# A change to a kernel

A Trainium2 kernel in raw Bass. Each change is traced through the code before it is run; then its result is given, and at the end why.

## The inputs

From the reference program:

~~~python
D_MODEL = 1024
BATCH = 1
SEQ = 256
DEPTH = 2
LRU_WIDTH = 512
LRU_BLOCKS = 8
LRU_BLOCK = LRU_WIDTH // LRU_BLOCKS
LRU_C = 8.0
CONV_WIDTH = 4
RWKV_HEADS = 8
RWKV_HEAD = 64
RWKV_WIDTH = RWKV_HEADS * RWKV_HEAD
W_LORA = 64
A_LORA = 64
G_LORA = 128
LN_X_EPS = 1e-5 * RWKV_HEAD
MLSTM_HEADS = 8
MLSTM_HEAD = 128
MLSTM_WIDTH = MLSTM_HEADS * MLSTM_HEAD
MLSTM_CHUNK = 128
D_FF = 2816
N_EXPERTS = 8
TOP_K = 2
EXPERT_BLOCK = 256
RMS_EPS = 1e-6
EVEN_IN = 2 * LRU_WIDTH + 3 * RWKV_WIDTH + W_LORA + A_LORA + G_LORA
ODD_IN = 2 * MLSTM_WIDTH + 2 * MLSTM_HEADS
kernel_name = 'hybrid_rglru_rwkv7_mlstm_moe'
~~~

The reference program's inputs, by name, type and shape:

~~~text
x: float32 [1, 256, 1024]
l0_norm_mix: float32 [1024]
l0_w_in: float32 [1024, 2816]
l0_conv_w: float32 [4, 512]
l0_conv_b: float32 [512]
l0_gate_a_w: float32 [8, 64, 64]
l0_gate_a_b: float32 [512]
l0_gate_x_w: float32 [8, 64, 64]
l0_gate_x_b: float32 [512]
l0_lru_lambda: float32 [512]
l0_shift_mu: float32 [1792]
l0_w0: float32 [512]
l0_w_up: float32 [64, 512]
l0_a0: float32 [512]
l0_a_up: float32 [64, 512]
l0_g_up: float32 [128, 512]
l0_k_k: float32 [512]
l0_k_a: float32 [512]
l0_r_k: float32 [8, 64]
l0_ln_x_w: float32 [512]
l0_ln_x_b: float32 [512]
l0_w_out: float32 [1024, 1024]
l0_norm_ffn: float32 [1024]
l0_ffn_w1: float32 [1024, 2816]
l0_ffn_w3: float32 [1024, 2816]
l0_ffn_w2: float32 [2816, 1024]
l1_norm_mix: float32 [1024]
l1_w_in: float32 [1024, 2064]
l1_conv_w: float32 [4, 1024]
l1_conv_b: float32 [1024]
l1_wq: float32 [8, 128, 128]
l1_wk: float32 [8, 128, 128]
l1_wv: float32 [8, 128, 128]
l1_ig_b: float32 [8]
l1_fg_b: float32 [8]
l1_mh_norm_w: float32 [1024]
l1_w_out: float32 [1024, 1024]
l1_norm_ffn: float32 [1024]
l1_router: float32 [1024, 8]
l1_moe_w1: float32 [8, 1024, 2816]
l1_moe_w3: float32 [8, 1024, 2816]
l1_moe_w2: float32 [8, 2816, 1024]
final_norm: float32 [1024]
~~~

## The kernel

This version passes the check below. Parts that the changes do not touch are left out, as marked.

~~~python
from contextlib import ExitStack
import numpy as np
import concourse.bass as bass
from concourse import mybir
ALU = mybir.AluOpType
ACT = mybir.ActivationFunctionType
AX = mybir.AxisListType
F32 = mybir.dt.float32
I32 = mybir.dt.int32
U32 = mybir.dt.uint32
U8 = mybir.dt.uint8
P = 128
T = 256
D = 1024
KD = D // P
CH = T // P
# ... lines 17 to 20 left out
E = 8
# ... lines 22 to 26 left out
SLOTS = 96
PASSES = -(-T // SLOTS)
HALF = F // 2
QN = HALF // 4
NB = QN // 32
STAGES = 2 * E
UNITS = STAGES * KD
# ... lines 34 to 40 stand in the diff
                  ("l0_gate_x_b", 4), ("l0_lru_lambda", 4), ("l0_shift_mu", 14), ("l0_w0", 4),
                  ("l0_a0", 4), ("l0_k_k", 4), ("l0_k_a", 4), ("l0_r_k", 4), ("l0_ln_x_w", 4),
                  ("l0_ln_x_b", 4), ("l0_norm_ffn", 8), ("l1_norm_mix", 8), ("l1_conv_w", 32),
                  ("l1_conv_b", 8), ("l1_mh_norm_w", 8), ("l1_norm_ffn", 8), ("moe_norm", 8)]:
    VECS[_name] = NV
    NV += _n
EPS, MEAN_D, ONES, BLK, IDENT, BLKM, SU, FLOOR, IOTA, ROWS = [2 * (i > 0) + P * (i - (i > 0)) for i in range(10)]
# ... lines 48 to 54 stand in the diff
    c = np.zeros((P, NCONST), np.float32)
    c[:, IDENT:IDENT + P] = s == t
# ... lines 57 to 59 left out
    c[:, BLKM:BLKM + P] = (s // HD == t // HD) / HD
    c[:, SU:SU + P] = s < t
# ... lines 62 to 67 stand in the diff
    c[:, TOK], c[:, TOK + 1] = p + 1, p + 1 + P
    c[:, QUARTER], c[:, SIDE] = p // 32, p // 64
# ... lines 70 to 85 left out
def hybrid_rglru_rwkv7_mlstm_moe(nc, A, out):
    ctx = ExitStack()
    with ctx:
        def sb(name, shape, dt=F32):
            return ctx.enter_context(nc.sbuf_tensor(name, shape, dt))
        def sem(name):
            return ctx.enter_context(nc.semaphore(name))
        REG = RS * D
        W = sb("W", [P, 3 * REG])
        RA, RB, RC = 0, REG, 2 * REG
# ... lines 96 to 98 left out
        S = sb("S", [P, SN])
        cf = sb("cf", [P, NCONST])
        lm = sb("lm", [P, 2 * L], U8)
        vec = sb("vec", [P, NV])
        misc = sb("misc", [P, 96])
        rs = sb("rs", [P, T])
        ps = ctx.enter_context(nc.psum_tensor("ps", [P, 8, 512], F32))
# ... lines 106 to 112 left out
        def con(at, rows=slice(0, P), n=P):
            return cf[rows, at:at + n]
        WIN_BLOCKS = [(20, 2), (12, 2), (14, 2), (8, 4), (0, 4), (16, 4), (4, 4)]
        win = []
        at = RA
# ... lines 118 to 126 left out
        at = 0
# ... lines 128 to 193 left out
        at = 0
# ... lines 195 to 213 left out
        at = 0
        xg = view(S, take(E * KD * SLOTS), "p (e k s) -> p e k s", e=E, k=KD, s=SLOTS)
# ... lines 216 to 218 left out
        hidT = view(S, at0, "p (b t n) -> p b t n", b=2, t=3, n=QN)
        OHg = view(S, at0, "p (e c s) -> p e c s", e=E, c=CH, s=P)
        SG = view(S, take(E * T), "p (e t) -> p e t", e=E, t=T)
        OH = view(S, take(CH * E * SLOTS), "p (c e s) -> p c e s", c=CH, e=E, s=SLOTS)
        xtok = xn[:, :, :].rearrange("p (c k) t -> p c (k t)", c=CH)
# ... lines 224 to 226 left out
        landed, turned = SG[:, 0:3, :].rearrange("p e t -> p (e t)"), SG[:, 3:6, :].rearrange("p e t -> p (e t)")
        yback = view(S, 0, "p (a c n) -> p a c n", a=2, c=CH, n=D)
        UN = 2 * 4 * QN
        w13 = [view(W, UN * i, "p (w q n) -> p w q n", w=2, q=4, n=QN) for i in range(USLOTS)]
        at1 = UN * USLOTS
        w2t = [W[:, at1 + D * i:at1 + D * (i + 1)] for i in range(DSLOTS)]
        at1 += D * DSLOTS
        ye = W[:, at1:at1 + D]
        rt = W[:, at1 + D:at1 + D + 128].rearrange("p (n e) -> p n e", n=16)
# ... lines 236 to 241 left out
        junk = hidT[:, :, :, :].rearrange("p b t n -> p (b t n)")[:, 0:2048].rearrange("p (c n) -> p c n", c=4)
        vrow, tok4 = misc[:, 0:24], misc[:, 24:48]
        v6, t6, t7 = misc[:, 48:56], misc[:, 56:64], misc[:, 64:72]
        zero = S[:, 11584:11584 + D]
        gb = sb("gb", [8, 2])
# ... lines 247 to 252 stand in the diff
        x_rows = nc.dram_tensor("x_rows", (T + 1, D), F32, kind="Internal").ap()
        in_x, in_con, in_late = sem("in_x"), sem("in_con"), sem("in_late")
        in_d = [sem(f"in_d{i}") for i in range(DSLOTS)]
        in_win = in_d[0:7]
        in_wo0 = sem("in_wo0")
        in_u = [sem(f"in_u{i}") for i in range(USLOTS)]
        in_w1, in_w3, in_w2 = in_u[0:3], in_u[3:6], in_u[6:9]
        U_BASE, D_BASE = 2, 1
        in_xm, in_z, in_qkv, in_wo1, in_rt, in_wrt = sem("in_xm"), sem("in_z"), sem("in_qkv"), sem("in_wo1"), sem("in_rt"), sem("in_wrt")
        stored = sem("stored")
        in_x2, in_win2, in_small0 = in_xm, in_z, in_wo1
        in_m, IM0 = in_con, 32
        dve_seq, act_seq, pool_seq = sem("dve_seq"), sem("act_seq"), sem("pool_seq")
        sq_done, mean_done, root_done, xn_done = sem("sq_done"), sem("mean_done"), sem("root_done"), sem("xn_done")
        zeroed, sum_done = sem("zeroed"), sem("sum_done")
        proj, part, mixed, lgact = sem("proj"), sem("part"), sem("mixed"), sem("lgact")
        omm_done, lora_act, kk_sq, kk_sum, kk_root, kk_ready = [sem(n) for n in
            ("omm_done", "lora_act", "kk_sq", "kk_sum", "kk_root", "kk_ready")]
        z_done, sg_done, am_done, a_done, g_done, g_out, cum_done, e_done = [sem(n) for n in
            ("z_done", "sg_done", "am_done", "a_done", "g_done", "g_out", "cum_done", "e_done")]
        lam_exp, sp4_done, lgelu = sem("lam_exp"), sem("sp4_done"), sem("lgelu")
        conv0, lgate, lgate_out, lth, lroot, y_lru = [sem(n) for n in
            ("conv0", "lgate", "lgate_out", "lth", "lroot", "y_lru")]
        ops_done, tr_done, tr_out, pair_done, pair_out, xt_init, m_raw, low_done, scaled = [sem(n) for n in
            ("ops_done", "tr_done", "tr_out", "pair_done", "pair_out", "xt_init", "m_raw", "low_done", "scaled")]
        bonus_out = sem("bonus_out")
        zmm, zcp, xmm, xcp = sem("zmm"), sem("zcp"), sem("xmm"), sem("xcp")
        nv_done, nv_out, u_done, u_out, st_done, st_out, y_done, y_out = [sem(n) for n in
            ("nv_done", "nv_out", "u_done", "u_out", "st_done", "st_out", "y_done", "y_out")]
        ln_mm, ln_c, ln_sq, ln_root, bonus_mm, y_rw = [sem(n) for n in
            ("ln_mm", "ln_c", "ln_sq", "ln_root", "bonus_mm", "y_rw")]
        wo_done, res_done = sem("wo_done"), sem("res_done")
        up_done, silu_done, hid_done, down_done = [sem(n) for n in ("up_done", "silu_done", "hid_done", "down_done")]
        xw_done, raw_out, down_fin = sem("xw_done"), sem("raw_out"), sem("down_fin")
        gt_done, p1, rows_in, row_m, rows_done, gtr_done, gtok_out = [sem(n) for n in
            ("gt_done", "p1", "rows_in", "row_m", "rows_done", "gtr_done", "gtok_out")]
        xm_out, z_out, conv1, xc_done, qkv_done, qk_out, kv_out = [sem(n) for n in
            ("xm_out", "z_out", "conv1", "xc_done", "qkv_done", "qk_out", "kv_out")]
        kq_done, dlog_done, exp_done, sT_done, nd_done, nd_out = [sem(n) for n in
            ("kq_done", "dlog_done", "exp_done", "sT_done", "nd_done", "nd_out")]
# ... lines 293 to 300 stand in the diff
            ("m_u", "m_silu", "m_hid", "m_ht", "m_d", "m_yout", "m_sc", "m_add", "m_gather", "m_xg")]
        pool_io, g_in, y_sent = sem("pool_io"), sem("g_in"), sem("y_sent")
        pos_shifted, PS0 = flag_done, 1
        xs_done, XS0 = lam_exp, 1
        y_half, YH0 = xt_init, 1
# ... lines 306 to 308 left out
        xg_done, XG0 = omm_done, 3
        ADDS = 4
        def adds(n, e):
            return 0 if n == 0 else ADDS + (2 * E + 2) * (n - 1) + 2 * e
        def xgs(n):
# ... lines 314 to 319 stand in the diff
            if g == 0:
                return ()
            if g == 1:
                turns = {3: (0,), 5: (1,), 6: (2,), 7: (3, 4)}
            elif g % 2:
# ... lines 325 to 336 left out
        def half(i):
            return slice(HD * i, HD * i + HD)
        @block.sync
        def _(sp):
# ... lines 341 to 385 left out
            for h in range(8):
                sp.dma_start(m_all[:, h, :], m_rows[h:h + 1, :].broadcast_to([P, T])).then_inc(in_m, 16)
            sp.wait_ge(p1, 4)
# ... lines 389 to 398 stand in the diff
                    load_u(n, u + USLOTS)
            def refill_up(n, g):
                for k in range(KD):
                    refill_unit(n, g * KD + k)
            def refill_down(n, pair):
                for v in (2 * pair + DSLOTS, 2 * pair + 1 + DSLOTS):
                    if v < TILES:
                        sp.wait_ge(m_d, NB * E * n + pair + 1)
                        load_d(n, v)
            def first_refills():
                for g in range(STAGES):
                    for k in range(KD):
                        refill_unit(0, g * KD + k)
                        if g * KD + k == LAST:
                            sp.wait_ge(m_u, LAST + 1)
                            sp.dma_start(wrow, A["wf"].broadcast_to([P, D])).then_inc(in_wf, 16)
# ... lines 415 to 435 left out
            load_u(0, 8)
            for v in range(DSLOTS):
# ... lines 438 to 447 stand in the diff
                    sp.wait_ge(m_d, NB * E * n)
                    for v in range(DSLOTS):
                        load_d(n, v)
                    refills(n)
                sp.wait_ge(m_u, UNITS * PASSES)
                sp.dma_start(wrow, A["wf"].broadcast_to([P, D])).then_inc(in_wf, 16)
            for c, i in ((0, 0), (0, 1), (1, 0), (1, 1)):
                sp.wait_ge(xn_done, 3 * KD + 4 + 2 * c + i + 1)
                sp.dma_start(out[c * P:(c + 1) * P, 512 * i:512 * (i + 1)], xtok[:, c, 512 * i:512 * (i + 1)]).then_inc(stored, 16)
            sp.wait_ge(stored, 16 * 4)
        @block.gpsimd
        def _(pool):
            n = [0]
            def step(ins):
                n[0] += 1
                ins.then_inc(pool_seq, 1)
                pool.wait_ge(pool_seq, n[0])
# ... lines 465 to 467 left out
            nc.gpsimd.tensor_copy(XX[:, :, :, :, :].rearrange("p q x j t -> p (q x j) t"),
                                  con(EYE, n=L).unsqueeze(1).broadcast_to([P, 32, L])).then_inc(xt_init, 1)
            pool.wait_ge(e_done, 2)
            pool.wait_ge(ops_done, 1)
            for src, dst in ((Bm, Bs), (Kt, Ks)):
                nc.gpsimd.tensor_tensor(dst.rearrange("p j (c t) -> p (j c) t", c=NC), src[:, :, :].rearrange("p j (c t) -> p (j c) t", c=NC),
                                        DSC.rearrange("p j c -> p (j c)").unsqueeze(2).broadcast_to([P, 4 * NC, L]), ALU.mult).then_inc(scaled, 1)
            pool.wait_ge(m_raw, 2)
            for lv in range(2, LV):
                nc.gpsimd.tensor_tensor(ML[:, lv - 1].rearrange("p q j t -> p (q j) t"), M[:, :, :, :].rearrange("p q j t -> p (q j) t"),
                                        con(LOW + (lv - 1) * L, n=L).unsqueeze(1).broadcast_to([P, 16, L]), ALU.mult).then_inc(low_done, 1)
# ... lines 479 to 482 left out
            for i in range(2 * CH):
                pool.dma_start(y_rows[1 + P * i:1 + P * (i + 1), :], zero).then_inc(pool_io, 16)
            pool.wait_ge(pool_io, 16 * 5)
            pool.wait_ge(res_done, 16)
# ... lines 487 to 495 stand in the diff
            for c in range(CH):
# ... lines 497 to 513 stand in the diff
        @block.tensor
        def _(pe):
            def mm(o, l, r, start, stop, **kw):
                return nc.tensor.matmul(o, l, r, start=start, stop=stop, **kw)
# ... lines 518 to 521 left out
            def drained(turn):
# ... lines 523 to 525 left out
                elif i in SHIFTED:
                    pe.wait_ge(mixed, 2 * SHIFTED.index(i) + 2)
                else:
                    pe.wait_ge(lgact, 2 * (5, 6, 9, 10).index(i) + 2)
            def project(turn):
# ... lines 531 to 534 left out
                if turn >= 4:
                    drained(turn - 4)
# ... lines 537 to 543 left out
            def lru_gate(turn):
                i = TURNS[turn][1]
                drained(turn - 4)
# ... lines 547 to 898 left out
            def tokens(i):
                for c in range(CH):
                    for k in range(4):
                        ins = nc.tensor.transpose(ps[:, 4 + 2 * i + c, k * P:(k + 1) * P], x[:, 4 * i + k, c * P:(c + 1) * P], con(IDENT))
                    ins.then_inc(tk_done, 1)
# ... lines 904 to 907 left out
            ins.then_inc(lg_done, 1)
            tokens(1)
            pe.wait_ge(sel_done, 1)
            mm(ps[:, 0, 16:24], con(SU), rt[:, 12, :], True, True)
            mm(ps[:, 0, 24:32], con(ONES), rt[:, 12, :], True, False)
            mm(ps[:, 0, 24:32], con(SU), rt[:, 13, :], False, True).then_inc(pos_done, 1)
            pe.wait_ge(tk_out, 1)
            mm(ps[:, 4, 0:8], con(ONES), rt[:, 12, :], True, False)
            mm(ps[:, 4, 0:8], con(ONES), rt[:, 13, :], False, True).then_inc(count_done, 1)
            def gather_first(j):
                if j == 0:
                    pe.wait_ge(oh_done, 1)
                    pe.wait_ge(tk_out, 4)
                if j >= 2:
# ... lines 922 to 929 stand in the diff
                pe.wait_ge(oh_done, 2 * n + (1 if i == 0 else 2))
                if n:
                    pe.wait_ge(xs_done, XS0 + CH)
                o, w = (e1 - e0) * SLOTS, KD * n * len(GATHERS)
                for k in range(KD):
                    if i == 0:
                        bank, at = k // 2, (k % 2) * o
                    else:
                        bank, at = 6 + k % 2, 0
                        if k >= 2:
                            pe.wait_ge(m_xg, xgs(n) + 4 + 8 * (i - 1) + k - 1)
                        elif i == 2:
                            pe.wait_ge(m_xg, xgs(n) + 12)
                        else:
                            pe.wait_ge(sg_out, sgs(n) + 3 + k)
                    for c in range(CH):
                        rows = xsc[:, c, :].rearrange("p (m k) -> p k m", k=KD)[:, k, :] if i else xsc[:, c, k * P:(k + 1) * P]
                        ins = mm(ps[:, bank, at:at + o], rows,
                                 OH[:, c, e0:e1, :].rearrange("p e s -> p (e s)"), c == 0, c == 1)
                    if i or k % 2:
                        ins.then_inc(m_gather, 1)
            def slot_rows():
                pe.wait_ge(oh_done, 2)
# ... lines 953 to 956 left out
            def scatter_matrices(n):
# ... lines 958 to 963 left out
                for i in range(4):
                    if i >= 2:
                        pe.wait_ge(sg_out, sgs(n) + i - 1)
                    for u in range(2):
                        for c in range(CH):
# ... lines 969 to 984 stand in the diff
            def up(n, g):
                e = g // 2
# ... lines 987 to 1005 stand in the diff
                                         w13[u % USLOTS][:, w, q, :], k == 0, k == KD - 1)
                    ins.then_inc(m_u, 1)
                    if n == 0 and g == 0 and k < 2:
                        gather_first(k + 2)
                    for e2, p in pairs_behind(g, k) if n == 0 else ():
# ... lines 1011 to 1024 stand in the diff
                    if turn == 2 and n == 0 and e < E - 1:
                        for u in range(2):
                            h, b = divmod(2 * p + u, NB)
                            v = 2 * NB * e + 2 * p + u
                            for g in range(4):
                                ins = mm(ps[32 * g:32 * g + 32, 7, 0:T], hidT[:, h, 1, 32 * b:32 * b + 32], w2t[v % DSLOTS][:, T * g:T * (g + 1)],
# ... lines 1031 to 1040 left out
                ins.then_inc(m_d, 1)
# ... lines 1042 to 1050 left out
            def experts(n):
# ... lines 1052 to 1057 left out
                pe.wait_ge(m_xg, xgs(n) + 20)
# ... lines 1059 to 1071 left out
                for c in range(CH):
                    scatter(n, E - 1, c)
# ... lines 1074 to 1079 stand in the diff
                for n in range(1, PASSES):
                    pe.wait_ge(m_add, adds(n, 0))
                    experts(n)
        @block.scalar
        def _(act):
            n = [0]
            def step(ins):
                n[0] += 1
                ins.then_inc(act_seq, 1)
                act.wait_ge(act_seq, n[0])
            A_ = nc.scalar.activation
            act.dma_start(vec[:, :], A["vecs"]).then_inc(in_con, 16)
# ... lines 1092 to 1109 left out
            def shifted(i):
                act.wait_ge(proj, i + 1)
                act.wait_ge(omm_done, i + 2 if i < 2 else 1)
                for u in range(2):
                    m = MIXAT[PAIRS[i][2] + u]
                    A_(mix[:, m, :], ps[:, i % 4, u * T:(u + 1) * T], ACT.Copy, scale=OMM[:, m:m + 1]).then_inc(part, 1)
# ... lines 1116 to 1223 left out
            for j in range(8):
                if j == 6:
                    act.wait_ge(gtr_done, 1)
                    A_(gtok[:, :, :], ps[:, 5, 0:40].rearrange("p (c h) -> p c h", c=5), ACT.Copy).then_inc(gtok_out, 1)
# ... lines 1228 to 1236 left out
            for i in range(4):
# ... lines 1238 to 1240 left out
                A_(k1[:, 2 * i:2 * i + 2, :], ps[:, b0 + 1, :].rearrange("p (u t) -> p u t", u=2), ACT.Copy).then_inc(qk_out, 1)
            def weighted_out(h):
                act.wait_ge(nd_done, h + 1)
                A_(hr[:, h, :, :].rearrange("p c d -> p (c d)"), ps[:, 4 + h % 2, 0:2 * P + 2], ACT.Copy).then_inc(nd_out, 1)
# ... lines 1245 to 1257 left out
            def tokens_out(i):
                for c in range(CH):
                    act.wait_ge(tk_done, 2 * i + c + 1)
                    A_(xtok[:, c, 512 * i:512 * (i + 1)], ps[:, 4 + 2 * i + c, :], ACT.Copy).then_inc(tk_out, 1)
            tokens_out(0)
            act.wait_ge(ms_out, 1)
            A_(rt[:, 6, 4:6], rt[:, 6, 4:6], ACT.Sqrt, bias=con(EPS, n=1)).then_inc(root_done, 1)
            tokens_out(1)
            def gathered(n, i):
                e0, e1 = GATHERS[i]
                for k in range(KD):
                    if i == 0:
                        act.wait_ge(m_gather, xgs(n) + k // 2 + 1)
                        src = ps[:, k // 2 if n else 6 + k // 2 % 2, (k % 2) * (e1 - e0) * SLOTS:(k % 2 + 1) * (e1 - e0) * SLOTS]
                    else:
                        act.wait_ge(m_gather, xgs(n) + 4 + 8 * (i - 1) + k + 1)
                        src = ps[:, 6 + k % 2, 0:(e1 - e0) * SLOTS]
                    ins = A_(xg[:, e0:e1, k, :], src.rearrange("p (e s) -> p e s", e=e1 - e0), ACT.Copy, scale=col("moe_norm" if i else "l1_norm_ffn", k))
                    if i or k % 2:
                        ins.then_inc(m_xg, 1)
            def scatter_matrices(n):
                for i in range(4):
                    act.wait_ge(sgt_done, sgs(n) + i + 1)
# ... lines 1281 to 1301 stand in the diff
                    if i or e == E - 1:
                        ins.then_inc(m_yout, 1)
            def experts(n):
                if n:
                    gathered(n, 0)
# ... lines 1307 to 1320 left out
            act.wait_ge(rt_exp_in, 1)
            A_(rt[:, 6, 0:2], rt[:, 6, 0:2], ACT.Exp).then_inc(rt_exp, 1)
# ... lines 1323 to 1327 left out
            act.wait_ge(flag_done, 1)
            over = act.value_load(flag[0:1, 0:1], min_val=0, max_val=1)
            experts(0)
            with act.If(over != 0):
# ... lines 1332 to 1339 stand in the diff
                act.wait_ge(xn_done, 3 * KD + 2 * c + i + 1)
                A_(junk[:, 2 * c + i, :], xtok[:, c, 512 * i:512 * (i + 1)], ACT.Square, accum_out=fsum[:, 2 * c + i:2 * c + i + 1]).then_inc(sq_done, 1)
# ... lines 1342 to 1345 left out
        def _(dve):
            V = nc.vector
            n = {}
            def step(ins, s=dve_seq):
                n[s.name] = n.get(s.name, 0) + 1
                ins.then_inc(s, 1)
                dve.wait_ge(s, n[s.name])
# ... lines 1353 to 1373 left out
            V.tensor_scalar(OMM, vec[:, mu0:mu0 + 14], -1.0, 1.0, ALU.mult, ALU.add).then_inc(omm_done, 1)
            V.tensor_scalar(OKA, vec[:, VECS["l0_k_a"]:VECS["l0_k_a"] + 4], -1.0, 1.0, ALU.mult, ALU.add)
            def raw_scaled(i):
                dve.wait_ge(proj, i + 1)
                raw = ps[:, i, :].rearrange("p (u t) -> p u t", u=2)
                V.tensor_tensor(raw, raw, rs[:, :].unsqueeze(1).broadcast_to([P, 2, T]), ALU.mult).then_inc(omm_done, 1)
# ... lines 1380 to 1389 left out
            def shift(i):
                dve.wait_ge(part, 2 * SHIFTED.index(i) + 2)
# ... lines 1392 to 1448 left out
            def pair(i):
                c2, kind = divmod(i, 3)
                dve.wait_ge(pair_done, i + 1)
                for par in range(2):
                    q, src = 2 * c2 + par, ps[:, 4 + 2 * (i % 2) + par, :]
# ... lines 1454 to 1671 left out
            dve.wait_ge(lg_done, 1)
            logits = [ps[:, 1, 16 * c:16 * c + 8] for c in range(CH)]
            iota8 = cf[:, IOTA:IOTA + 8]
# ... lines 1675 to 1687 left out
            V.tensor_copy(rt[:, 6, 4:6], ps[:, 1, 8:32:16]).then_inc(ms_out, 1)
# ... lines 1689 to 1691 left out
            dve.wait_ge(pos_done, 1)
            step(V.tensor_tensor(rt[:, 14:16, :], rt[:, 14:16, :], ps[:, 0, 16:32].rearrange("p (c e) -> p c e", c=CH), ALU.add))
            def gather_matrices(es, scaled):
                for e in es:
                    for c in range(CH):
                        if scaled:
                            ins = V.tensor_scalar(OH[:, c, e, :], con(IOTA, n=SLOTS), rt[:, 14 + c, e:e + 1], rt[:, 6, 4 + c:5 + c], ALU.is_equal, ALU.mult)
                        else:
                            ins = V.tensor_scalar(OH[:, c, e, :], con(IOTA, n=SLOTS), rt[:, 14 + c, e:e + 1], None, ALU.is_equal)
                ins.then_inc(oh_done, 1)
            def row_matrices(es):
                for e in es:
# ... lines 1704 to 1719 stand in the diff
            for c in range(CH):
                ins = V.tensor_scalar(rt[:, c, :], rt[:, c, :], con(TOK + c, n=1), None, ALU.add)
            step(ins)
            step(V.tensor_tensor(rt[:, 6, 0:2], rt[:, 2:4, 1], rt[:, 2:4, 0], ALU.subtract))
            step(V.tensor_tensor(rt[:, 6, 0:2], rt[:, 6, 0:2], rt[:, 6, 4:6], ALU.mult), rt_exp_in)
            dve.wait_ge(rt_exp, 1)
            step(V.tensor_scalar(rt[:, 7, 0:2], rt[:, 6, 0:2], 1.0, None, ALU.add))
            step(V.reciprocal(rt[:, 7, 0:2], rt[:, 7, 0:2]))
            step(V.tensor_tensor(rt[:, 7, 2:4], rt[:, 7, 0:2], rt[:, 6, 0:2], ALU.mult))
            for c in range(CH):
                V.tensor_scalar(rt[:, 8 + c, :], iota8, rt[:, 4 + c, 0:1], rt[:, 7, c:c + 1], ALU.is_equal, ALU.mult)
# ... lines 1731 to 1740 stand in the diff
                                con(PICK, n=32).unsqueeze(1).broadcast_to([P, 16, 32]), ALU.mult)
                step(V.tensor_tensor(rowsel[:, 16:24, :], ps[:, 7, 0:T].rearrange("p (b s) -> p b s", s=32),
                                     con(PICK, n=32).unsqueeze(1).broadcast_to([P, 8, 32]), ALU.mult))
                step(V.reduce_sum(vrow, rowsel, AX.X))
                step(V.tensor_scalar(tok4, vrow, T + 0.5, -float(T), ALU.is_gt, ALU.mult))
# ... lines 1746 to 1753 left out
                V.tensor_scalar(sidx[:, 0, :], t6, con(SIDE, n=1), None, ALU.add)
                V.tensor_scalar(sidx[:, 1, :], t7, con(QUARTER, n=1), None, ALU.add)
                dve.wait_ge(sgt_done, 1)
                dve.wait_ge(pool_io, 16 * 7)
# ... lines 1758 to 1768 stand in the diff
            def add_half(first, c, i, done):
                dve.wait_ge(m_sc, first + 2 * c + i + 1)
# ... lines 1771 to 1782 stand in the diff
                    V.tensor_tensor(hid, sil[:, i % 2, :], ps[:, 2 * t + 1, 0:QN], ALU.mult).then_inc(m_hid, 1)
                    dve.wait_ge(m_hid, i + 1)
                    if t == 0:
                        if g == 0:
                            dve.wait_ge(sgt_done, sgs(n + 1))
                        if g >= 2:
                            dve.wait_ge(m_d, NB * (E * n + e - 1) + (NB if h else 6))
                    V.transpose(hidT[:, h, t, :], hid).then_inc(m_ht, 1)
            def experts(n):
# ... lines 1792 to 1797 stand in the diff
                for e in range(E):
                    if e < E - 1:
# ... lines 1800 to 1806 left out
                    elif n == 0:
                        dve.wait_ge(pool_io, 16 * 11)
                        for a in range(2):
                            for c in range(CH):
                                ins = V.scalar_tensor_tensor(xtok[:, c, :], yback[:, a, c, :], rt[:, 7, 2 * a + c:2 * a + c + 1], xtok[:, c, :], ALU.mult, ALU.add)
                            step(ins)
                last_out(n)
            def added(n):
                for c, i in ((0, 0), (0, 1), (1, 0), (1, 1)):
                    add_half(adds(n, E - 1), c, i, m_add)
                dve.wait_ge(m_add, adds(n + 1, 0))
            dve.wait_ge(flag_done, 1)
            over = dve.value_load(flag[0:1, 0:1], min_val=0, max_val=1)
            experts(0)
            with dve.If(over != 0):
                dve.wait_ge(xs_done, XS0 + CH)
                for turn in range(1, PASSES):
# ... lines 1824 to 1832 stand in the diff
            def scaled(c, i):
                o = slice(512 * i, 512 * (i + 1))
                V.scalar_tensor_tensor(xtok[:, c, o], xtok[:, c, o], frec[:, c:c + 1], wrow[:, o], ALU.mult, ALU.mult).then_inc(xn_done, 1)
# ... lines 1836 to 1853 left out
def inputs_of(i):
# ... lines 1855 to 1859 left out
    for name, at in VECS.items():
# ... lines 1861 to 1890 left out
    w13 = np.stack([by_rows(a(name)) for name in ("l1_moe_w1", "l1_moe_w3")], 4)
    o["moe13"] = np.ascontiguousarray(w13).reshape(UNITS * P, 8 * QN)
    w2 = a("l1_moe_w2").reshape(E, 4, 2, NB, 32, D).transpose(0, 2, 3, 1, 4, 5)
    o["moe2"] = np.ascontiguousarray(w2).reshape(TILES * P, D)
    o["cf"], o["lm"] = constants()
    return o
# ... lines 1897 to 1903 stand in the diff
    hybrid_rglru_rwkv7_mlstm_moe(nc, A, out)
    r = run_bass_kernel_spmd(nc, [arrays], core_ids=[0])
    return np.ascontiguousarray(r.results[0]["out"]).reshape(1, T, D)
~~~

## The check

Each version is built for the chip and then run in the instruction-level simulator with its race detector on. The run must end, and the outputs must be finite and agree with the reference within bounds. A version can fail by a data race, a semaphore race, a deadlock, NaN or inf, wrong values, a read of memory that it has not written, or a refusal by the build. The simulator fills memory that was never written with NaN and refuses most reads of bytes that still belong to an earlier tile. The race detector takes semaphore waits and drains, with what follows from them, as order. Queue order serves between TensorE's matmuls and transposes, except in the row-tile case below; on another engine it does not order a compute instruction's write after an earlier compute instruction's read, whatever the distance. It also counts as data races, when nothing orders them, two engines on one PSUM bank and 32-partition quadrant, reads included; two matmuls from different row tiles of one tiling mode into one bank and quadrant; and two Pool instructions in which different Q7 cores both read or both write the same 16 partitions, the cores being counted from each operand's start partition. A wait on an engine's compute instruction covers its earlier compute instructions. Most reads of SBUF or PSUM bytes last written under another tensor's name are refused, padding included.

## Change 1, to the kernel above

~~~diff
--- before.py
+++ after.py
@@ -34,7 +34,10 @@
 TILES = STAGES * NB
 USLOTS = 9
 DSLOTS = 7
-GATHERS = ((0, 2), (2, 5), (5, 8))
+GATHERS = ((0, 1), (1, 4), (4, 8))
+SMALL = (1, 7)
+SMALL_CAP = 64
+ORDER = [7] + [SMALL.index(p) if p in SMALL else len(SMALL) + [q for q in range(1, E) if q not in SMALL].index(p) for p in range(1, E)]
 VECS = {}
 NV = 0
 for _name, _n in [("l0_norm_mix", 8), ("l0_conv_w", 16), ("l0_conv_b", 4), ("l0_gate_a_b", 4),
@@ -48,7 +51,9 @@
 MASKS, LOW, EYE = ROWS + P, ROWS + 2 * P, ROWS + 2 * P + (LV - 1) * L
 MEANS, PICK = EYE + L, EYE + L + 32
 TOK, QUARTER, SIDE, EVEN, ODD, SPARE6, SPARE7 = [PICK + 32 + i for i in (0, 2, 3, 4, 5, 6, 7)]
-NCONST = PICK + 40
+RANKS, FIRST_KEY, SHORT, CAPS = [PICK + 40 + E * i for i in range(4)]
+ROWS_LAST = PICK + 40 + 4 * E
+NCONST = ROWS_LAST + P
 YROWS = 2 * T + 1 + P // 4 + P // 2
 def constants():
     s, t = np.arange(P)[:, None], np.arange(P)[None, :]
@@ -62,6 +67,11 @@
     c[:, FLOOR:FLOOR + P] = np.where(s <= t, 0.0, 1000.0)
     c[:, IOTA:IOTA + P] = t
     c[:, ROWS:ROWS + P] = np.concatenate([np.arange(32), np.arange(64, 96), np.arange(32, 64), np.arange(32, 64)])
+    c[:, ROWS_LAST:ROWS_LAST + P] = np.concatenate([np.arange(32), np.arange(64, 96), np.arange(32), np.arange(64, 96)])
+    c[:, RANKS:RANKS + E] = ORDER
+    c[:, FIRST_KEY:FIRST_KEY + E] = [100000.0] + list(range(1, E))
+    c[:, SHORT:SHORT + E] = [32.0 * (p in SMALL) for p in range(E)]
+    c[:, CAPS:CAPS + E] = [SMALL_CAP if p in SMALL else SLOTS for p in range(E)]
     c[:, MEANS + 8] = 1.0 / D
     c[:, PICK:PICK + 32] = s % 32 == np.arange(32)[None, :]
     p = np.arange(P)
@@ -247,6 +257,13 @@
         idx = sb("idx", [P, CH, 8], U32)
         flag = sb("flag", [1, 1], I32)
         gidx = sb("gidx", [P, 24], U32)
+        chosen_expert = sb("chosen_expert", [1, E], I32)
+        srt = hidT[:, :, :, :].rearrange("p b t n -> p (b t n)")
+        old4, new4 = [srt[:, i:i + 32].rearrange("p (a e) -> p a e", a=4) for i in (0, 32)]
+        key, rank, place = [srt[:, i:i + 8] for i in (64, 72, 80)]
+        less, perm = [srt[:, i:i + 64].rearrange("p (a e) -> p a e", a=8) for i in (96, 160)]
+        moved = srt[:, 256:512].rearrange("p (a b e) -> p a b e", a=4, b=8)
+        chosen = srt[:, 512:544].rearrange("p (c k e) -> p c k e", c=CH, k=2)
         sidx = idx
         y_rows = nc.dram_tensor("y_rows", (YROWS, D), F32, kind="Internal").ap()
         m_rows = nc.dram_tensor("m_rows", (8, T), F32, kind="Internal").ap()
@@ -293,8 +310,8 @@
         rden_done, rms_done, yt_done, ytr_done, y1_done = [sem(n) for n in
             ("rden_done", "rms_done", "yt_done", "ytr_done", "y1_done")]
         wrt_done, parts_out, ms_out = sem("wrt_done"), sem("parts_out"), sem("ms_out")
-        lg_done, tk_done, tk_out, rt_exp_in, rt_exp, sel_done, pos_done, pos_out, slots_done, flag_done = [sem(n) for n in
-            ("lg_done", "tk_done", "tk_out", "rt_exp_in", "rt_exp", "sel_done", "pos_done", "pos_out", "slots_done", "flag_done")]
+        lg_done, tk_done, tk_out, rt_exp_in, rt_exp, sel_done, pos_done, count_out, slots_done, flag_done = [sem(n) for n in
+            ("lg_done", "tk_done", "tk_out", "rt_exp_in", "rt_exp", "sel_done", "pos_done", "count_out", "slots_done", "flag_done")]
         count_done = sem("count_done")
         oh_done, ohg_done, sgt_done, sg_out = [sem(n) for n in ("oh_done", "ohg_done", "sgt_done", "sg_out")]
         m_u, m_silu, m_hid, m_ht, m_d, m_yout, m_sc, m_add, m_gather, m_xg = [sem(n) for n in
@@ -314,6 +331,16 @@
             return 0 if n == 0 else 20 * n - 16
         def sgs(n):
             return 0 if n == 0 else 4 * n - 3
+        def tiles(n, g):
+            return (0, 2) if n == 0 and g // 2 in SMALL else (0, 1, 2)
+        def hids(n, g):
+            return sum(len(tiles(m, i)) for m in range(n) for i in range(STAGES)) + sum(len(tiles(n, i)) for i in range(g))
+        def yts(n):
+            return 0 if n == 0 else (E + 1) * n - 1
+        def gins(e):
+            return sum(16 * len(tiles(0, 2 * i)) for i in range(1, e + 1))
+        def sents(e):
+            return sum(16 if i in SMALL else 32 for i in range(e))
         SQ = {"mix0": 0, "ffn0": 1, "mix1": 2, "ffn1": 3, "final": 4}
         def pairs_behind(g, k):
             e, turns = (g - 1) // 2, {}
@@ -389,10 +416,21 @@
             sp.dma_start(wo1, A["l1_w_out"].rearrange("(k p) n -> p k n", p=P)).then_inc(in_wo1, 16)
             u13 = A["moe13"].rearrange("(u p) n -> u p n", p=P)
             u2 = A["moe2"].rearrange("(u p) n -> u p n", p=P)
+            expert = {}
+            def read_experts():
+                for p in range(1, E):
+                    expert[p] = sp.value_load(chosen_expert[0:1, p:p + 1], min_val=1, max_val=E - 1)
+            def chosen_rows(src, p, i, n):
+                at = sp.snap(expert[p] * n + i, min_val=n, max_val=E * n - 1)
+                return src[bass.ds(at, 1)].rearrange("u p n -> (u p) n")
             def load_u(n, u):
-                sp.dma_start(w13[(UNITS * n + u) % USLOTS], u13[u].rearrange("p (w q n) -> p w q n", w=2, q=4)).then_inc(in_u[(UNITS * n + u) % USLOTS], 16)
+                p, i = divmod(u, 2 * KD)
+                src = chosen_rows(u13, p, i, 2 * KD) if p else u13[u]
+                sp.dma_start(w13[(UNITS * n + u) % USLOTS], src.rearrange("p (w q n) -> p w q n", w=2, q=4)).then_inc(in_u[(UNITS * n + u) % USLOTS], 16)
             def load_d(n, v):
-                sp.dma_start(w2t[(TILES * n + v) % DSLOTS], u2[v]).then_inc(in_d[(TILES * n + v) % DSLOTS], 16)
+                p, i = divmod(v, 2 * NB)
+                src = chosen_rows(u2, p, i, 2 * NB) if p else u2[v]
+                sp.dma_start(w2t[(TILES * n + v) % DSLOTS], src).then_inc(in_d[(TILES * n + v) % DSLOTS], 16)
             def refill_unit(n, u):
                 if u + USLOTS < UNITS:
                     sp.wait_ge(m_u, UNITS * n + u + 1)
@@ -438,10 +476,12 @@
                 load_d(0, v)
             sp.wait_ge(flag_done, 1)
             over = sp.value_load(flag[0:1, 0:1], min_val=0, max_val=1)
+            read_experts()
             first_refills()
             with sp.If(over != 0):
                 sp.wait_ge(in_wf, WF0 + 16)
                 for n in range(1, PASSES):
+                    read_experts()
                     sp.wait_ge(m_u, UNITS * n)
                     for i in range(USLOTS):
                         load_u(n, i)
@@ -487,9 +527,9 @@
             nc.gpsimd.memset(xmp[:, :, 0:3], 0.0).then_inc(zeroed, 1)
             nc.gpsimd.memset(vx[:, :, :, P:P + 1], 1.0).then_inc(zeroed, 1)
             def gather(e):
-                if e > 2:
-                    pool.wait_ge(xg_done, XG0 + e - 2)
-                for b in range(3):
+                if e > 1:
+                    pool.wait_ge(xg_done, XG0 + e - 1)
+                for b in tiles(0, 2 * e):
                     nc.gpsimd.indirect_dma_start(landed[:, T * b:T * (b + 1)], None, x_rows.rearrange("r (i n) -> (r i) n", i=4),
                                                  bass.IndirectOffsetOnAxis(ap=gidx[:, 3 * e + b:3 * e + b + 1], axis=0)).then_inc(g_in, 16)
             pool.wait_ge(xs_done, XS0 + CH)
@@ -497,17 +537,18 @@
                 pool.dma_start(x_rows[1 + P * c:1 + P * (c + 1), :], xmv[:, c, :]).then_inc(pool_io, 16)
             pool.wait_ge(pool_io, 16 * 7)
             pool.wait_ge(ix_done, IX0 + 1)
-            for e in range(2, 4):
+            for e in range(1, 3):
                 gather(e)
             for e in range(E - 1):
                 pool.wait_ge(m_yout, e + 1)
                 nc.gpsimd.indirect_dma_start(y_rows.rearrange("r (h n) -> (r h) n", h=2), bass.IndirectOffsetOnAxis(ap=sidx[:, 0, e:e + 1], axis=0),
                                              ye[:, 0:512], None).then_inc(y_sent, 16)
-                nc.gpsimd.indirect_dma_start(y_rows.rearrange("r (h n) -> (r h) n", h=4), bass.IndirectOffsetOnAxis(ap=sidx[:, 1, e:e + 1], axis=0),
-                                             ye[:, 512:768], None).then_inc(y_sent, 16)
-                if e + 4 < E:
-                    gather(e + 4)
-            pool.wait_ge(y_sent, 32 * (E - 1))
+                if e not in SMALL:
+                    nc.gpsimd.indirect_dma_start(y_rows.rearrange("r (h n) -> (r h) n", h=4), bass.IndirectOffsetOnAxis(ap=sidx[:, 1, e:e + 1], axis=0),
+                                                 ye[:, 512:768], None).then_inc(y_sent, 16)
+                if e + 3 < E:
+                    gather(e + 3)
+            pool.wait_ge(y_sent, sents(E - 1))
             for a in range(2):
                 for c in range(CH):
                     pool.dma_start(yback[:, a, c, :], y_rows[1 + T * a + P * c:1 + T * a + P * (c + 1), :]).then_inc(pool_io, 16)
@@ -922,8 +963,8 @@
                     pe.wait_ge(m_xg, j - 1)
                 for k in (2 * j, 2 * j + 1):
                     for c in range(CH):
-                        ins = mm(ps[:, 6 + j % 2, (k % 2) * 2 * SLOTS:(k % 2 + 1) * 2 * SLOTS],
-                                 xtok[:, c, k * P:(k + 1) * P], OH[:, c, 0:2, :].rearrange("p e s -> p (e s)"), c == 0, c == 1)
+                        ins = mm(ps[:, 6 + j % 2, (k % 2) * SLOTS:(k % 2 + 1) * SLOTS],
+                                 xtok[:, c, k * P:(k + 1) * P], OH[:, c, 0, :], c == 0, c == 1)
                 ins.then_inc(m_gather, 1)
             def gather(n, i):
                 e0, e1 = GATHERS[i]
@@ -969,16 +1010,24 @@
                             ins = nc.tensor.transpose(ps[:, 6 + i % 2, u * T + c * P:u * T + (c + 1) * P], OHg[:, 2 * i + u, c, :], con(IDENT))
                     ins.then_inc(sgt_done, 1)
             def scatter(n, e, c):
+                if n == 0:
+                    if c == 0:
+                        pe.wait_ge(m_hid, hids(0, STAGES))
+                        pe.wait_ge(m_yout, E)
+                        pe.wait_ge(y_half, YH0 + 1)
+                    for i in range(2):
+                        h = half(i)
+                        mm(ps[:, 2 * c + i, :], SG[h, e, c * P:(c + 1) * P], ye[h, 0:512], True, True).then_inc(m_sc, 1)
+                    return
                 if e == E - 1:
-                    if n or adds(n, e):
-                        pe.wait_ge(m_add, adds(n, e))
+                    pe.wait_ge(m_add, adds(n, e))
                 elif c == 0:
-                    pe.wait_ge(m_yout, (E + 1) * n + e + 1)
-                pe.wait_ge(m_hid, 3 * (STAGES * n + min(2 * e + 3, STAGES - 1)) + 1 + c)
+                    pe.wait_ge(m_yout, yts(n) + e + 1)
+                pe.wait_ge(m_hid, hids(n, min(2 * e + 3, STAGES - 1)) + 1 + c)
                 for i in range(2):
                     if e == E - 1 and c == 0:
-                        pe.wait_ge(m_yout, (E + 1) * n + e + i + 1)
-                        pe.wait_ge(y_half, YH0 + 2 * n + i + 1)
+                        pe.wait_ge(m_yout, yts(n) + e + i + 1)
+                        pe.wait_ge(y_half, YH0 + 2 * n + i)
                     ins = mm(ps[:, 2 * c + i, :], SG[:, e, c * P:(c + 1) * P], ye[:, 512 * i:512 * (i + 1)], True, True)
                     if i or e == E - 1:
                         ins.then_inc(m_sc, 1)
@@ -987,19 +1036,20 @@
                 if g >= 4 and g % 2 == 0 and n:
                     pe.wait_ge(m_add, adds(n, e - 1))
                 if n == 0 and g == 0:
-                    pe.wait_ge(flag_done, 1)
-                if n == 0 and g >= 4 and g % 2 == 0:
-                    pe.wait_ge(xg_done, XG0 + e - 1)
-                if n and g in (0, 4, 10):
-                    pe.wait_ge(m_xg, xgs(n) + {0: 4, 4: 12, 10: 20}[g])
+                    pe.wait_ge(count_out, 1)
+                if n == 0 and g >= 2 and g % 2 == 0:
+                    pe.wait_ge(xg_done, XG0 + e)
+                if n and g in (0, 2, 8):
+                    pe.wait_ge(m_xg, xgs(n) + {0: 4, 2: 12, 8: 20}[g])
+                before = (n, g - 1) if g else (n - 1, STAGES - 1)
                 for k in range(KD):
                     u = UNITS * n + g * KD + k
                     pe.wait_ge(in_u[u % USLOTS], 16 * (U_BASE + u // USLOTS + 1))
                     if n == 0 and g == 0:
                         pe.wait_ge(m_xg, k // 2 + 1)
-                    for t in range(3):
+                    for t in tiles(n, g):
                         if k == 0 and (n or g):
-                            pe.wait_ge(m_hid, 3 * (STAGES * n + g) - 2 + t)
+                            pe.wait_ge(m_hid, hids(*before) + (tiles(*before).index(t) + 1 if t in tiles(*before) else 0))
                         for w in range(2):
                             for q in range(4):
                                 ins = mm(ps[32 * q:32 * q + 32, 2 * t + w, 0:QN], xg[:, e, k, 32 * t:32 * t + 32],
@@ -1011,14 +1061,15 @@
                         down(0, e2, p)
             def down(n, e, p):
                 if p == 0:
-                    pe.wait_ge(m_ht, 3 * (STAGES * n + 2 * e + 1))
-                    pe.wait_ge(m_yout, (E + 1) * n + e)
+                    pe.wait_ge(m_ht, hids(n, 2 * e + 1))
+                    if n or e:
+                        pe.wait_ge(m_yout, yts(n) + e)
                     if n == 0 and e == 0:
                         pe.wait_ge(ix_done, IX0 + 1)
                         pe.wait_ge(sg_out, 1)
                 if p == 5:
-                    pe.wait_ge(m_ht, 3 * (STAGES * n + 2 * e + 2))
-                for turn in range(3):
+                    pe.wait_ge(m_ht, hids(n, 2 * e + 2))
+                for turn in range(2 if n == 0 and e in SMALL else 3):
                     if turn < 2:
                         v = TILES * n + 2 * NB * e + 2 * p + turn
                         pe.wait_ge(in_d[v % DSLOTS], 16 * (D_BASE + v // DSLOTS + 1))
@@ -1074,6 +1125,7 @@
             gather_first(0)
             gather_first(1)
             up(0, 0)
+            pe.wait_ge(flag_done, 1)
             over = pe.value_load(flag[0:1, 0:1], min_val=0, max_val=1)
             first_experts()
             with pe.If(over != 0):
@@ -1281,21 +1333,25 @@
                     A_(SG[:, 2 * i:2 * i + 2, :].rearrange("p e t -> p (e t)"), ps[:, 6 + i % 2, :], ACT.Copy).then_inc(sg_out, 1)
             def gate(n, g):
                 act.wait_ge(m_u, KD * (STAGES * n + g + 1))
-                for t in range(3):
-                    i = 3 * (STAGES * n + g) + t
+                for j, t in enumerate(tiles(n, g)):
+                    i = hids(n, g) + j
                     if i >= 2:
                         act.wait_ge(m_hid, i - 1)
                     A_(sil[:, i % 2, :], ps[:, 2 * t, 0:QN], ACT.Silu).then_inc(m_silu, 1)
             def expert_out(n, e):
                 act.wait_ge(m_d, NB * (E * n + e + 1))
-                if n == 0 and e:
-                    act.wait_ge(y_sent, 32 * e)
-                if n == 0 and e < E - 1:
-                    A_(ye[:, 0:512], ps[:, 6, :], ACT.Copy)
-                    A_(ye[:, 512:768], ps[:, 7, 0:T], ACT.Copy).then_inc(m_yout, 1)
+                if n == 0:
+                    if e:
+                        act.wait_ge(y_sent, sents(e))
+                    if e == E - 1:
+                        A_(ye[:, 0:256], ps[:, 6, 0:256], ACT.Copy).then_inc(m_yout, 1)
+                    elif e in SMALL:
+                        A_(ye[:, 0:512], ps[:, 6, :], ACT.Copy).then_inc(m_yout, 1)
+                    else:
+                        A_(ye[:, 0:512], ps[:, 6, :], ACT.Copy)
+                        A_(ye[:, 512:768], ps[:, 7, 0:T], ACT.Copy).then_inc(m_yout, 1)
                     return
-                if n:
-                    act.wait_ge(m_sc, adds(n, e))
+                act.wait_ge(m_sc, adds(n, e))
                 for i in range(2):
                     for b2 in range(1 if e == E - 1 else 2):
                         ins = A_(ye[64 * b2:64 * b2 + 64, 512 * i:512 * (i + 1)], ps[64 * i:64 * i + 64, 6 + b2, :], ACT.Copy)
@@ -1332,8 +1388,8 @@
                 for turn in range(1, PASSES):
                     expert_out(turn - 1, E - 1)
                     experts(turn)
-                act.wait_ge(m_d, NB * E * PASSES)
-                act.wait_ge(m_sc, adds(PASSES - 1, E - 1))
+                expert_out(PASSES - 1, E - 1)
+                act.wait_ge(m_sc, adds(PASSES, 0))
             A_(misc[:, 86:87], con(EPS, n=1), ACT.Sqrt)
             expert_out(0, E - 1)
             for c, i in ((0, 0), (0, 1), (1, 0), (1, 1)):
@@ -1704,16 +1760,42 @@
                     for c in range(CH):
                         ins = V.tensor_scalar(OH[:, c, e, :], con(IOTA, n=SLOTS), rt[:, 14 + c, e:e + 1], rt[:, c, e:e + 1], ALU.is_equal, ALU.mult)
                 return ins
-            def scatter_rows(es):
+            def scatter_rows(es, order):
                 for e in es:
                     for c in range(CH):
-                        ins = V.tensor_scalar(OHg[:, e, c, :], con(ROWS), rt[:, 14 + c, e:e + 1], rt[:, 8 + c, e:e + 1], ALU.is_equal, ALU.mult)
+                        ins = V.tensor_scalar(OHg[:, e, c, :], con(order), rt[:, 14 + c, e:e + 1], rt[:, 8 + c, e:e + 1], ALU.is_equal, ALU.mult)
                 ins.then_inc(ohg_done, 1)
-            gather_matrices(range(0, 2), True)
+            gather_matrices(range(0, 1), True)
+            def across(v):
+                return v.unsqueeze(1).broadcast_to([P, E, E])
+            V.tensor_copy(old4[:, 0:2, :], rt[:, 14:16, :])
+            V.tensor_copy(old4[:, 3, :], iota8)
             dve.wait_ge(count_done, 1)
-            step(V.reduce_max(rt[:, 6, 2:3], ps[:, 4, 0:8], AX.X))
-            step(V.tensor_scalar(rt[:, 6, 3:4], rt[:, 6, 2:3], float(SLOTS), None, ALU.is_gt))
+            step(V.tensor_copy(old4[:, 2, :], ps[:, 4, 0:8]), count_out)
+            step(V.scalar_tensor_tensor(key, old4[:, 2, :], float(E), con(FIRST_KEY, n=E), ALU.mult, ALU.add))
+            step(V.tensor_tensor(less, across(key), key.unsqueeze(2).broadcast_to([P, E, E]), ALU.is_lt))
+            step(V.reduce_sum(rank, less, AX.X))
+            step(V.tensor_tensor(perm, across(rank), con(RANKS, n=E).unsqueeze(2).broadcast_to([P, E, E]), ALU.is_equal))
+            V.tensor_tensor(less, perm.rearrange("p a e -> p e a"), across(iota8), ALU.mult)
+            for a in range(4):
+                ins = V.tensor_tensor(moved[:, a], perm, across(old4[:, a, :]), ALU.mult)
+            step(ins)
+            V.reduce_sum(place, less, AX.X)
+            step(V.reduce_sum(new4, moved, AX.X))
+            V.tensor_copy(chosen_expert[0:1, :], new4[0:1, 3, :])
+            step(V.tensor_tensor(new4[:, 2, :], new4[:, 2, :], con(CAPS, n=E), ALU.subtract))
+            step(V.reduce_max(rt[:, 6, 2:3], new4[:, 2, :], AX.X))
+            step(V.tensor_scalar(rt[:, 6, 3:4], rt[:, 6, 2:3], 0.0, None, ALU.is_gt))
             V.tensor_copy(flag[0:1, 0:1], rt[0:1, 6, 3:4]).then_inc(flag_done, 1)
+            step(V.tensor_scalar(old4[:, 0:2, :], new4[:, 0:2, :], 31.5, None, ALU.is_gt))
+            step(V.tensor_tensor(old4[:, 0:2, :], old4[:, 0:2, :], con(SHORT, n=E).unsqueeze(1).broadcast_to([P, CH, E]), ALU.mult))
+            step(V.tensor_tensor(rt[:, 14:16, :], new4[:, 0:2, :], old4[:, 0:2, :], ALU.add))
+            for c in range(CH):
+                for k in range(2):
+                    ins = V.tensor_scalar(chosen[:, c, k, :], iota8, rt[:, 4 + c, k:k + 1], None, ALU.is_equal)
+            step(ins)
+            step(V.tensor_tensor(chosen, chosen, place.unsqueeze(1).unsqueeze(1).broadcast_to([P, CH, 2, E]), ALU.mult))
+            step(V.reduce_sum(rt[:, 4:6, 0:2], chosen, AX.X))
             for c in range(CH):
                 ins = V.tensor_scalar(rt[:, c, :], iota8, rt[:, 4 + c, 1:2], float(T), ALU.is_equal, ALU.mult)
             step(ins)
@@ -1731,10 +1813,10 @@
                 ins = V.tensor_scalar(rt[:, 10 + c, :], iota8, rt[:, 4 + c, 1:2], rt[:, 7, 2 + c:3 + c], ALU.is_equal, ALU.mult)
             step(ins)
             step(V.tensor_tensor(rt[:, 8:10, :], rt[:, 8:10, :], rt[:, 10:12, :], ALU.add))
-            scatter_rows(range(E - 1, E))
-            row_matrices(range(2, E))
+            scatter_rows(range(E - 1, E), ROWS_LAST)
+            row_matrices(range(1, E))
             dve.wait_ge(m_gather, 4)
-            row_matrices(range(0, 2)).then_inc(oh_done, 1)
+            row_matrices(range(0, 1)).then_inc(oh_done, 1)
             def slots():
                 dve.wait_ge(rr_done, RR0 + 1)
                 V.tensor_tensor(rowsel[:, 0:16, :], ps[:, 6, :].rearrange("p (b s) -> p b s", s=32),
@@ -1758,11 +1840,15 @@
                 V.tensor_copy(SG[:, E - 1, :], ps[:, 7, T:2 * T]).then_inc(sg_out, 1)
                 V.tensor_scalar(gidx[:, :], tok4, 4.0, con(QUARTER, n=1), ALU.mult, ALU.add).then_inc(ix_done, 1)
             def gathered(e):
-                dve.wait_ge(g_in, 48 * (e - 1))
-                step(V.transpose(turned, landed))
+                dve.wait_ge(g_in, gins(e))
+                for b in tiles(0, 2 * e):
+                    ins = V.transpose(turned[:, T * b:T * (b + 1)], landed[:, T * b:T * (b + 1)])
+                step(ins)
                 w0 = VECS["moe_norm"]
-                V.tensor_tensor(xg[:, e, :, :].rearrange("p k (b s) -> p b k s", b=3), turned.rearrange("p (b k s) -> p b k s", b=3, k=KD),
-                                vec[:, w0:w0 + KD].unsqueeze(1).unsqueeze(3).broadcast_to([P, 3, KD, 32]), ALU.mult).then_inc(xg_done, 1)
+                for b in tiles(0, 2 * e):
+                    ins = V.tensor_tensor(xg[:, e, :, 32 * b:32 * b + 32], turned[:, T * b:T * (b + 1)].rearrange("p (k s) -> p k s", k=KD),
+                                          vec[:, w0:w0 + KD].unsqueeze(2).broadcast_to([P, KD, 32]), ALU.mult)
+                ins.then_inc(xg_done, 1)
             def add(n, e, c):
                 dve.wait_ge(m_sc, adds(n, e) + c + 1)
                 V.tensor_tensor(xtok[:, c, :], xtok[:, c, :], ps[:, 2 * c:2 * c + 2, :].rearrange("p b n -> p (b n)"), ALU.add).then_inc(m_add, 1)
@@ -1771,12 +1857,15 @@
                 return V.tensor_tensor(xtok[:, c, 512 * i:512 * (i + 1)], xtok[:, c, 512 * i:512 * (i + 1)], ps[:, 2 * c + i, :], ALU.add).then_inc(done, 1)
             def last_out(n):
                 dve.wait_ge(m_d, NB * E * (n + 1))
+                if n == 0:
+                    V.tensor_copy(ye[:, 256:512], ps[:, 6, 256:512]).then_inc(y_half, 1)
+                    return
                 for i in range(2):
                     V.tensor_copy(ye[64:128, 512 * i:512 * (i + 1)], ps[64 * i:64 * i + 64, 7, :]).then_inc(y_half, 1)
             def hidden(n, g):
                 e, h = divmod(g, 2)
-                for t in range(3):
-                    i = 3 * (STAGES * n + g) + t
+                for j, t in enumerate(tiles(n, g)):
+                    i = hids(n, g) + j
                     dve.wait_ge(m_silu, i + 1)
                     if i:
                         dve.wait_ge(m_ht, i)
@@ -1792,6 +1881,8 @@
                 hidden(n, 0)
                 if n == 0:
                     slots()
+                if n == 0:
+                    gathered(1)
                 hidden(n, 1)
                 if n == 0:
                     gathered(2)
@@ -1824,9 +1915,9 @@
                     added(turn - 1)
                     V.tensor_scalar(rt[:, 14:16, :], rt[:, 14:16, :], -float(SLOTS), None, ALU.add).then_inc(pos_shifted, 1)
                     dve.wait_ge(pos_shifted, PS0 + turn)
-                    gather_matrices(range(0, 2), False)
-                    gather_matrices(range(2, E), False)
-                    scatter_rows(range(E))
+                    gather_matrices(range(0, 1), False)
+                    gather_matrices(range(1, E), False)
+                    scatter_rows(range(E), ROWS)
                     experts(turn)
                 dve.wait_ge(m_sc, adds(PASSES, 0))
                 dve.wait_ge(in_wf, WF0 + 32)
@@ -1897,7 +1988,7 @@
 def kernel(**inputs):
     import concourse.bacc as bacc
     from concourse.bass_utils import run_bass_kernel_spmd
-    nc = bacc.Bacc("TRN2", target_bir_lowering=False, num_devices=1)
+    nc = bacc.Bacc("TRN2", target_bir_lowering=False, num_devices=1, dynamic_dma_scratch_size=8192)
     arrays = {f"in_{k}": v for k, v in inputs_of(inputs).items()}
     A = {k[3:]: nc.dram_tensor(k, v.shape, mybir.dt.from_np(v.dtype), kind="ExternalInput").ap() for k, v in arrays.items()}
     out = nc.dram_tensor("out", (T, D), F32, kind="ExternalOutput").ap()
~~~

### Trace

1. Hunks in order:
- GATHERS becomes (0,1),(1,4),(4,8). SMALL=(1,7), SMALL_CAP=64 and ORDER are new.
- `cf` gains RANKS, FIRST_KEY, SHORT, CAPS and ROWS_LAST, 160 columns (640 bytes).
- `chosen_expert` is a new tensor; sort scratch `srt` lies on `hidT`, columns 0 to 543.
- Semaphore `pos_out` is replaced by `count_out`.
- Helpers `tiles`, `hids`, `yts`, `gins`, `sents` are new.
- SP loads take expert numbers from registers.
- Pool gathers start at e=1, and small experts skip one gather, place 1 also one scatter.
- PE: `gather_first` covers one expert; the last scatter of pass 0 is split by partition halves; `up` and `down` skip tile 1 for small places.
- ACT `expert_out` and DVE `last_out` now share the last expert's copy differently.
- DVE sorts experts by count and remaps positions and choices.
- The build passes `dynamic_dma_scratch_size=8192`.

2. Does the sort give a valid permutation? `key` is 8*count + e for e = 1..7, so it is unique; expert 0 gets 100000 more. `less[a,e] = key[e] < key[a]`, so `rank[0]=7`. ORDER is [7,0,2,3,4,5,6,1], so place 0 holds expert 0 and places 1 and 7 hold the two smallest. `perm[place,e]` is one where rank[e] equals ORDER[place]; `place[e]` sums place numbers, and `new4[3]` gives expert numbers. Each dependent operation follows a `step`. The un-stepped write of `less` is covered by the step after `moved`. The values are small integers, exact in fp32.

3. Is scratch read before it is written? `old4` rows 0:2 and 3 are copied, then row 2 with `step(..., count_out)`, before `key` and `moved` read them. `srt` columns reach 544, while `scatter_rows(range(E - 1, E), ROWS_LAST)` writes OHg columns 1792 to 2047 of the same tensor S. They do not overlap, and later `hidT` writes follow the stepped reads.

4. Do slots agree? A small place at position 40 becomes 72, inside tile 2; position 64 becomes 96, which is pass 1's slot 0. The largest, 255+32=287, fits 3*96 slots. The flag is `max(count - cap) > 0`, which marks just those cases.

5. SP: can `expert[p]` be read before `read_experts`? The first loads visible are u<9 and v<7, all with p=0 since 2*KD=16 and 2*NB=22. `chosen_expert` is written by DVE before the flag copy that raises `flag_done`, which SP waits on. For p≥1 the index runs from 16 to 127 in `u13`, in bounds.

6. Bank 4 holds the counts, and `up(0,0)` writes banks 0 to 5. PE waits `count_out` 1, raised by the DVE copy of `ps[:, 4, 0:8]`. PE's flag read now has its own `flag_done` wait. Closed.

7. Gathers: `gather(1)` has no predecessor and `gather(2)` waits XG0+1. The totals `gins(1)=32`, `gins(2)=80` match two and three DMAs of 16. `up(0,2)` waits XG0+1, raised by `gathered(1)`, which DVE runs before `hidden(0,1)`; that needs only the gather already issued. `gather(3)` now waits for `m_yout` 1, and PE finishes expert 0's down pairs during `up(0,2)`. The DVE lines placing `gathered(3)` onward are left out, so their position cannot be checked.

8. Counts: `hids(0,2)=6`, `hids(0,4)=10` (two tiles for each of g=2,3). PE's wait for tile 2 at g=3 is 6 + index 1 + 1 = 8, which is g=2's second tile. At g=4, tile 1 was absent in g=3, so its wait is `hids(0,3)`=8, and bank use by g=1 is long covered. `sents(7)=7*32-16=208`, matching the Pool increments for e = 0..6.

9. Last expert of pass 0. With place 7 small, only bank 6 carries down output: partitions 0-63 feed output columns 0-511 and partitions 64-127 feed 512-1023. ROWS_LAST repeats slots 0-31, 64-95 in both halves. PE multiplies `SG[h, e, ...]` by `ye[h, 0:512]` into bank `2*c+i`: for c=0 banks 0 and 1, for c=1 banks 2 and 3. The two row tiles never share a bank. Values agree.

10. Who fills `ye[:, 0:512]`? ACT: `A_(ye[:, 0:256], ps[:, 6, 0:256], ACT.Copy).then_inc(m_yout, 1)`. DVE: `V.tensor_copy(ye[:, 256:512], ps[:, 6, 256:512]).then_inc(y_half, 1)`. Both read bank 6 over all four quadrants, at disjoint columns. Before the change ACT read bank 6 and DVE read bank 7. The Trainium skill's PSUM page states that ScalarE and VectorE reads of one bank and quadrant collide even at disjoint columns.

11. Does anything order these two reads? ACT waits `m_d` ≥ 88 and `y_sent` ≥ 208. DVE waits `pool_io` ≥ 176 and `m_d` ≥ 88. `pool_io` reaches 176 through Pool's waits on `m_yout` up to 7 and `y_sent` 208; ACT's last copy is `m_yout` 8, so it is not behind that wait. The other way, `y_half` is waited on, in the printed lines, only by PE in `scatter`. PE waits for both copies and orders neither against the other. After the common causes, PE's 88th `m_d` and the seventh scatter, the two reads are concurrent. Nothing in the printed lines separates them.

12. Is `ye` itself safe? ACT and DVE write disjoint columns, and both come after the scatters that read `ye`. That part closes; only the bank does not.

13. In the overflow branch, `expert_out(PASSES - 1, E - 1)` reads bank 6 on ACT while DVE's `last_out(n)` for n≥1 reads bank 7, so the branch stays separate there. The final `expert_out(0, E - 1)` after the If is the printed call that supplies the copy without overflow. With overflow, `expert_out(0, E - 1)` for turn 1 and `last_out(0)` meet in the same way. Both paths therefore carry the conflict.

14. Weighing: routing, counts and slots hold up where printed. The unseen position of `gathered(e+3)` and the SP register load are only possible troubles. The unordered ACT and DVE reads of bank 6 at pass 0's last expert occur on every path, and the check counts reads. The forecast is a data race as a PSUM bank conflict.

Verdict before the run: it fails with a data race (chance of passing: 7 in 100).

### Result

The version failed with a data race.

~~~text
PsumBankConflict: PSUM bank conflict (core 0): Activation READ(ps) and the earlier DVE READ(ps) both use PSUM bank 6, partitions 0-31, and nothing orders them: the earlier instruction is DVE instruction #660 and engine Activation is only synchronized with DVE instructions through #655.
Prior Instruction I-25425 : DVE TensorCopy wait:S[m_d]>=88 out=[dt.float32@W_set+32768:[[33792, 128], [1, 256]]] in=[dt.float32@ps_set+3328:[[4096, 128], [1, 256]]]  update:S[xt_init]++1
Current Instruction I-24147 : ACT Activation wait:S[y_sent]>=208 out=[dt.float32@W_set+32512:[[33792, 128], [1, 256]]] in=[dt.float32@ps_set+3072:[[4096, 128], [1, 256]], 0, 1, 0] func=ActivationFunctionType.Copy  update:S[m_yout]++1
~~~

## Trying a fix

Steps 10 and 11 found it: DVE instruction #660, the `TensorCopy` raising `xt_init` (`y_half`), and the Activation copy raising `m_yout` both read `ps` bank 6. Activation knows DVE only through #655. A wait on `y_half` before its copy supplies the missing order.

~~~diff
--- before.py
+++ after.py
@@ -1345,4 +1345,5 @@
                         act.wait_ge(y_sent, sents(e))
                     if e == E - 1:
+                        act.wait_ge(y_half, YH0 + 1)
                         A_(ye[:, 0:256], ps[:, 6, 0:256], ACT.Copy).then_inc(m_yout, 1)
                     elif e in SMALL:
~~~

`y_half` reaches `YH0 + 1` only with the DVE copy in `last_out(0)`, so the ACT read comes after it. That copy needs `m_d` 88 and `pool_io` 176, which rest on `m_yout` 7, never 8, so no cycle forms. The repeated `expert_out(0, E - 1)` after an overflow finds the count already reached. What remains is a second fault in the last scatter or the output stage, which the first stop could have hidden; that looks less likely than a pass. Chance of passing: 86 in 100.

The patched version passed the check.

The pass confirms that the missing order was the fault. It tests the overflow branch no further than its inputs enter it, and the patched version was not run on a chip. The patch cures the fault: the ACT read of bank 6 now follows the DVE read, and the split of the copy stays. It gives up the overlap of the two copies that the split allowed.

## Why change 1 failed

The deciding rule comes from the Trainium skill's PSUM page and from the check: two engines may not use one bank and 32-partition quadrant unordered, reads included. Before the change the banks protected these lines, since in pass 0 ACT copied from bank 6 and DVE from bank 7. On a chip the copied values can be wrong if the reads overlap: the page reports that such pairs raised `PSUM_COLLISION` and that colliding readers mostly got wrong data.

The trace in hindsight. The forecast was right, by the right cause: steps 10 and 11 name the pair and the bank. The counts of step 8 hold: `hids(0, g)` for g = 0 to 4 is 0, 3, 6, 8, 10, so the wait for tile 2 at g=3 is 8, and at g=4 the tile 1 wait is `hids(0,3)` = 8.
Step 7 rested on left-out lines for `gathered(3)` onward; the patched version's pass settles that doubt in the simulator, and likewise the register loads of pass 0. Neither result shows whether the overflow path of step 13 was run.

To carry over. When a change brings accesses of two engines to one PSUM bank and 32-partition quadrant, check that waits order the two, directly or through other engines, or move one to another bank or quadrant; disjoint columns do not help, even for reads.
